# Hybrid network: RWKV mixing, differential attention, gated MLPs and two attention layers

A Trainium2 kernel in raw Bass, and a series of changes to it. Each change is traced through the code, then its result is given.

The program records one instruction queue per engine in an `Engine` object and replays the queues at the end; `do` returns a semaphore token for each counted instruction, and later calls wait on such tokens. `V` and `A` are linked, so each of their instructions waits for the engine's previous counted one, while `P` is not linked and waits only on the tokens it is given. The eight PSUM banks go round through `take` and `give`, and a bank comes back with the tokens of the instructions that evacuated it. The large projections multiply operands split into high and low float32r parts, with three matmuls per contraction step. The RWKV part runs two blocks of 128 tokens: for each `g` the unit loop fills `per[g]` with the matrices of heads `2 * i + g`, and three `step` calls and an output loop apply them to `VN` and `US`.

## The inputs

The reference program's inputs, by name, type and shape:

~~~text
x: float32 [1, 256, 1024]
p: float32 [1, 1, 256, 256]
norm_mix_g: float32 [1, 1024]
w_in: float32 [1, 1024, 5376]
rwkv_mu: float32 [1, 1792]
rwkv_w0: float32 [1, 512]
rwkv_w2: float32 [1, 64, 512]
rwkv_a0: float32 [1, 512]
rwkv_a2: float32 [1, 64, 512]
rwkv_g2: float32 [1, 128, 512]
rwkv_k_k: float32 [1, 512]
rwkv_k_a: float32 [1, 512]
rwkv_r_k: float32 [1, 8, 64]
rwkv_lnx_w: float32 [1, 512]
rwkv_lnx_b: float32 [1, 512]
lam_q1: float32 [1, 64]
lam_k1: float32 [1, 64]
lam_q2: float32 [1, 64]
lam_k2: float32 [1, 64]
diff_subln_g: float32 [1, 128]
w_proj_a: float32 [1, 512, 1024]
w_proj_b: float32 [1, 512, 1024]
w_out: float32 [1, 1024, 1024]
norm_mlp_g: float32 [1, 1024]
w_ff1: float32 [1, 1024, 4096]
w_ff2: float32 [1, 4096, 1024]
norm_ple_g: float32 [1, 1024]
w_ple: float32 [1, 256, 1024]
w_ple_gate: float32 [1, 1024, 1024]
final_norm_g: float32 [1024]
norm_ffn1_2: float32 [2, 1024]
ffn1_w_gate_2: float32 [2, 1024, 2816]
ffn1_w_up_2: float32 [2, 1024, 2816]
ffn1_w_down_2: float32 [2, 2816, 1024]
norm_mix_2: float32 [2, 1024]
w_in_ab_2: float32 [1, 1024, 3072]
g_q_b_2: float32 [1, 64]
g_k_b_2: float32 [1, 64]
w_in_cd_2: float32 [1, 1024, 3080]
b_f_2: float32 [1, 8]
g_q_c_2: float32 [1, 64]
g_k_c_2: float32 [1, 64]
g_q_d_2: float32 [1, 64]
g_k_d_2: float32 [1, 64]
w_out_2: float32 [2, 1024, 1024]
norm_ffn2_2: float32 [2, 1024]
ffn2_w_gate_2: float32 [2, 1024, 2816]
ffn2_w_up_2: float32 [2, 1024, 2816]
ffn2_w_down_2: float32 [2, 2816, 1024]
~~~

## The kernel

This version passes the check below. Parts that the changes do not touch are left out, as marked.

~~~python
import math
from contextlib import ExitStack
import numpy as np
import concourse.bass as bass
from concourse import mybir
F = mybir.dt.float32
R = mybir.dt.float32r
ALU = mybir.AluOpType
ACT = mybir.ActivationFunctionType
AX = mybir.AxisListType
S = 256
D = 1024
EPS = 1e-6
BIG = -1.0e30
GAMMA = math.exp(-0.5)
LN_SHIFT = 30.0 * math.log(2.0)
NRAW = 4
NSPL = 3
PIECE = 2048
def stream_plan():
    plan = []
    def cols(name, layer, kt, c0, n, w):
        for c in range(c0, c0 + n, w):
            plan.append((name, layer, 0, kt, c, w))
    def deep(name, layer, kt, c0, w=1024):
        per = PIECE // w
        for k in range(0, kt, per):
            plan.append((name, layer, k, per, c0, w))
# ... lines 29 to 38 left out
    deep("w_ple", 0, 2, 0)
    def ffn(n, layer):
        for c in range(0, 2816, 256):
            cols(f"ffn{n}_w_gate_2", layer, 8, c, 256, 256)
            cols(f"ffn{n}_w_up_2", layer, 8, c, 256, 256)
        deep(f"ffn{n}_w_down_2", layer, 22, 0)
# ... lines 45 to 61 left out
COLS = [("norm_mix_g", 8), ("rwkv_mu", 14), ("rwkv_w0", 4), ("rwkv_a0", 4), ("rwkv_k_k", 4), ("rwkv_k_a", 4),
        ("rwkv_r_k", 4), ("rwkv_lnx_w", 4), ("rwkv_lnx_b", 4), ("diff_subln_g", 1), ("norm_mlp_g", 8),
        ("norm_ple_g", 8), ("norm_ffn1_2", 16), ("norm_mix_2", 16), ("norm_ffn2_2", 16)]
def col_at():
    at, n = {}, 0
    for name, w in COLS:
        at[name] = n
        n += w
    return at, n
CONSTS = [("ident", 128), ("strict", 128), ("incl", 128), ("dgt", 128), ("dgn", 128), ("ofn", 128),
          ("bones", 128), ("ones128", 128), ("ntri", 128), ("nones", 128), ("caus", 384), ("dil", 384),
          ("ndist", 384), ("cos", 128), ("sin", 128), ("eps", 8)]
def const_at():
    at, n = {}, 0
    for name, w in CONSTS:
        at[name] = (n, w)
        n += w
    return at, n
def constants():
    at, n = const_at()
    c = np.zeros((128, n), np.float32)
    def put(name, a):
        o, w = at[name]
        c[:a.shape[0], o:o + w] = a.reshape(a.shape[0], w)
# ... lines 86 to 110 left out
    put("eps", np.tile(np.array([EPS, 64 * 1e-5, 1e-5, LN_SHIFT / 2, 1.0, 0, 0, 0]), (128, 1)))
    return c
ROWS = [("final_norm_g", 1024)]
SMALL = [("lam", 256), ("gq", 64), ("gqs", 64), ("gk", 64), ("gks", 64),
         ("gqd", 64), ("gqds", 64), ("gkd", 64), ("gkds", 64), ("gqc", 64), ("gkc", 64),
         ("w2a2", 512), ("g2", 512), ("wf", 64), ("bf", 1)]
def small_at():
    at, n = {}, 0
    for name, w in SMALL:
        at[name] = (n, w)
        n += w
    return at, n
class Engine:
    def __init__(self, sem, linked=False):
        self.sem = sem
        self.linked = linked
        self.n = 0
        self.q = []
        self.passed = {}
    def wait(self, *tokens):
        for t in tokens:
            if t is None:
                continue
            if isinstance(t, list):
                self.wait(*t)
                continue
            sem, value = t
            if self.passed.get(id(sem), 0) < value:
                self.passed[id(sem)] = value
                self.q.append((_wait, (sem, value), {}, None))
    def do(self, f, *a, w=(), inc=True, **k):
        self.wait(*w)
        if self.linked and self.n:
            self.wait((self.sem, self.n))
        self.q.append((f, a, k, (self.sem, 1) if inc else None))
        if inc:
            self.n += 1
            return (self.sem, self.n)
        return None
    def dma(self, out, in_, sem, w=()):
        self.wait(*w)
        self.q.append((_dma, (out, in_), {}, (sem, 16)))
    def replay(self, e):
        for f, a, k, inc in self.q:
            ins = f(e, *a, **k)
            if inc:
                ins.then_inc(inc[0], inc[1])
def _wait(e, sem, value):
    e.wait_ge(sem, value)
def _dma(e, out, in_):
    return e.dma_start(out, in_)
def bc(ap, dim, n):
    shape = list(ap.shape)
    shape[dim] = n
    return ap.broadcast_to(shape)
def act(e, out, in_, func, **k):
    return e.activation(out, in_, func, **k)
def mm(e, out, a, b, start, stop):
    return e.matmul(out, a, b, start=start, stop=stop)
def tr(e, out, a, ident):
    return e.transpose(out, a, ident)
def cp(e, out, a):
    return e.tensor_copy(out, a)
def acopy(e, out, a):
    return e.copy(out, a)
def ts(e, out, a, s1, s2, op0, op1=None):
    if op1 is None:
        return e.tensor_scalar(out, a, s1, None, op0)
    return e.tensor_scalar(out, a, s1, s2, op0, op1)
def tt(e, out, a, b, op):
    return e.tensor_tensor(out, a, b, op)
def stt(e, out, a, s, b, op0, op1):
    return e.scalar_tensor_tensor(out=out, in0=a, scalar=s, in1=b, op0=op0, op1=op1)
def ttr(e, out, a, b, op0, op1, init, acc):
    return e.tensor_tensor_reduce(out, a, b, 1.0, init, op0, op1, acc)
def red(e, out, a, op):
    return e.tensor_reduce(out, a, AX.X, op)
def rcp(e, out, a):
    return e.reciprocal(out, a)
def scan(e, out, d0, d1, init, op0, op1):
    return e.tensor_tensor_scan(out, d0, d1, init, op0, op1)
def mset(e, out, v):
    return e.memset(out, v)
def program(nc, ws, xin, pin, colsin, constin, smallin, rowin, out):
    plan = stream_plan()
    CA, NCOL = col_at()
    KA, NK = const_at()
    SA, NS_ = small_at()
    with ExitStack() as ctx:
        def sem(name):
            return ctx.enter_context(nc.semaphore(name))
        P = Engine(sem("s_pe"))
        V = Engine(sem("s_dve"), linked=True)
        A = Engine(sem("s_act"), linked=True)
        G = Engine(sem("s_pool"))
        SP = Engine(sem("s_sp"))
# ... lines 207 to 212 left out
        def at(name, shape, dt, offset):
            return nc.alloc_sbuf_tensor_at(name, shape, dt, offset=offset)
        def fixed(name, shape, dt=F):
            size = 4 * int(np.prod(shape[1:]))
            t = at(name, shape, dt, top[0])
            top[0] += (size + 31) // 32 * 32
            return t
# ... lines 220 to 222 left out
        X = fixed("X", [128, 2, D])
        HH = fixed("HH", [128, 8, S], R)
        HL = fixed("HL", [128, 8, S], R)
# ... lines 226 to 233 left out
            def __init__(self, start=0):
                self.p = arena0 + start
            def __call__(self, shape, dt=F):
                size = 4 * int(np.prod(shape[1:]))
                names[0] += 1
                t = at(f"a{names[0]}", shape, dt, self.p)
                self.p += (size + 31) // 32 * 32
                assert self.p <= arena_end, (self.p - arena0, arena_end - arena0)
                return t
            def here(self):
                return self.p - arena0
        banks = [ctx.enter_context(nc.psum_tensor(f"ps{i}", [128, 512], F)) for i in range(8)]
        free = [(i, []) for i in range(8)]
        def take():
            return free.pop(0)
        def give(i, tokens):
            free.append((i, list(tokens)))
        def K(name, rows=128):
            o, w = KA[name]
            return const[0:rows, o:o + w]
        def SM(name, r0=0, r1=128):
            o, w = SA[name]
            return small[r0:r1, o:o + w]
        def col(name, i=0):
            o = CA[name] + i
            return cols[:, o:o + 1]
        ident = K("ident")
        def cK(name, i):
            o, _ = KA[name]
            return const[:, o + i:o + i + 1]
        eps6, epsgn, epssub, lnsh, one1 = [cK("eps", i) for i in range(5)]
        SP.dma(X[:, :, :], xin, s_const)
        SP.dma(cols[:, :], colsin, s_const)
        SP.dma(const[:, :], constin, s_const)
        SP.dma(small[:, :], smallin, s_const)
        t_const = (s_const, 64)
        raw_tok = {}
        spl_tok = {}
# ... lines 272 to 307 left out
        def done(tok):
            cursor[0] += 1
            split(tok)
        def mm3(o, ah, al, bh, bl, start, stop):
            P.do(mm, o, ah, bh, start, False, inc=False)
            P.do(mm, o, ah, bl, False, False, inc=False)
            return P.do(mm, o, al, bh, False, stop, inc=stop)
        def proj_t(name, layer, c, sh, sl, w, nk, deps, evac):
            wh, wl = piece(name, layer, 0, c)
            P.wait(*deps)
            got = []
            for j in range(0, w, 256):
                b, fr = take()
                P.wait(fr)
                o = banks[b][:, :].rearrange("p (a n) -> p a n", a=2)
                for u in range(2):
                    for k in range(nk):
                        a, z = j + 128 * u, j + 128 * u + 128
                        t = mm3(o[:, u, :], wh[:, k, a:z], wl[:, k, a:z], sh[:, k, :], sl[:, k, :],
                                k == 0, k == nk - 1)
                got.append((b, o, c + j, t))
            done(got[-1][3])
            for b, o, cc, t in got:
                give(b, evac(o, cc, t))
        def proj_n(name, layer, kts, c, width, sh, sl, deps, evac):
            per = PIECE // width
            nh = width // 512
            bk = [take() for _ in range(2 * nh)]
            for n, k0 in enumerate(range(0, kts, per)):
                wh, wl = piece(name, layer, k0, c)
                P.wait(*deps)
                if n == 0:
                    for _, fr in bk:
                        P.wait(fr)
                for k in range(per):
                    for b in range(2):
                        last = k0 + k == kts - 1
                        for h in range(nh):
                            o = banks[bk[nh * b + h][0]][:, :]
                            ah = sh[:, k0 + k, 128 * b:128 * b + 128]
                            al = sl[:, k0 + k, 128 * b:128 * b + 128]
                            P.do(mm, o, ah, wh[:, k, 512 * h:512 * h + 512], k0 + k == 0, False, inc=False)
                            P.do(mm, o, ah, wl[:, k, 512 * h:512 * h + 512], False, False, inc=False)
                            t = P.do(mm, o, al, wh[:, k, 512 * h:512 * h + 512], False, last)
                done(t)
            for b in range(2):
                for h in range(nh):
                    i = bk[nh * b + h][0]
                    give(i, evac(banks[i][:, :], b, h, t))
        xt = [[t_const], [t_const]]
        h_free = [None]
        def rms_stat(src_tok, scratch):
            ta = A.do(act, scratch[:, 0, :], X[:, 0, :], ACT.Square, accum_out=st[:, 0:1],
                      w=[src_tok[0], t_const])
            tv = V.do(ttr, scratch[:, 1, :], X[:, 1, :], X[:, 1, :], ALU.mult, ALU.add, 0.0, st[:, 1:2],
                      w=[src_tok[1], t_const])
            t1 = A.do(act, st[:, 2:4], st[:, 0:2], ACT.Ln, scale=1.0 / D, bias=eps6, w=[ta, tv])
            return A.do(act, st[:, 4:6], st[:, 2:4], ACT.Exp, scale=-0.5, w=[t1])
        def norm_t(gname, gi, ar):
            xs = ar([128, 2, D])
            tr_ = rms_stat(xt, xs)
            sc = []
            sc.append(V.do(ts, xs[:, 0, :], X[:, 0, :], st[:, 4:5], None, ALU.mult, w=[tr_]))
            sc.append(A.do(act, xs[:, 1, :], X[:, 1, :], ACT.Copy, scale=st[:, 5:6], w=[tr_]))
            toks = []
            for m in range(4):
                b, fr = take()
                P.wait(fr, *sc)
                o = banks[b][:, :].rearrange("p (a n) -> p a n", a=2)
                for u in range(2):
                    for q in range(2):
                        c = 2 * m + u
                        t = P.do(tr, o[:, u, 128 * q:128 * q + 128], xs[:, q, 128 * c:128 * c + 128], ident,
                                 inc=(u == 1 and q == 1))
                rd = []
                for u in range(2):
                    c = 2 * m + u
                    ta = A.do(act, HH[:, c, :], o[:, u, :], ACT.Copy, scale=col(gname, gi + c),
                              w=[t, h_free[0]])
                    rd.append(ta)
                for u in range(2):
                    c = 2 * m + u
                    g = col(gname, gi + c)
                    tv = V.do(stt, HL[:, c, :], o[:, u, :], g, HH[:, c, :].bitcast(F), ALU.mult, ALU.subtract,
                              w=[ta, h_free[0]])
                    rd.append(tv)
                give(b, rd)
                toks += rd
            return toks
        def x_add(factor=1.0):
            new = [[], []]
            def evac(o, b, h, t):
                xb = X[:, b, 512 * h:512 * h + 512]
                tv = V.do(stt, xb, o, factor, xb, ALU.mult, ALU.add, w=[t, xt[b]])
                new[b].append(tv)
                return [tv]
            return evac, new
        ar = Arena()
        hdep = norm_t("norm_mix_g", 0, Arena(0))
        C = ar([128, 14, S])
        ub = [ar([128, 2, S + 1]) for _ in range(2)]
        dtmp = ar([128, 2, S])
        tz = []
        for i in range(2):
            tz.append(V.do(mset, ub[i][:, :, 0:1], 0.0, w=[hdep]))
        low = ar.here()
        c_tok = {}
        u_free = [None, None]
        def shift_evac(o, c, t):
            i = (c // 256) % 2
            ta = A.do(acopy, ub[i][:, :, 1:S + 1], o, w=[t, tz[i], u_free[i], hdep])
            td = V.do(tt, dtmp[:, :, :], ub[i][:, :, 0:S], ub[i][:, :, 1:S + 1], ALU.subtract, w=[ta])
            for u in range(2):
                n = c // 128 + u
                tv = V.do(stt, C[:, n, :], dtmp[:, u, :], col("rwkv_mu", n), ub[i][:, u, 1:S + 1],
                          ALU.mult, ALU.add, w=[td])
                c_tok[n] = tv
            u_free[i] = tv
            return [ta]
        for c in range(0, 1792, 256):
            proj_t("w_in", 0, c, HH, HL, 256, 8, hdep, shift_evac)
        rT, kT, vT = C[:, 0:4, :], C[:, 4:8, :], C[:, 8:12, :]
        ctall = [c_tok[n] for n in range(14)]
        AR = ar([128, 4, 2, 2, 128])
        BT = ar([128, 4, 2, 128])
        KT = ar([128, 4, 2, 128])
        BON = ar([128, 4, S])
        VN = ar([128, 2, 512])
        keep = ar.here()
        sw = ar([128, 4, S])
        cum = ar([128, 4, 2, 128])
        EP = ar([128, 4, 2, 128])
        aa = ar([128, 4, S])
        sg = C[:, 13, :]
        t12 = A.do(act, C[0:64, 12, :], C[0:64, 12, :], ACT.Tanh, w=[ctall])
        tsg = A.do(act, sg, sg, ACT.Sigmoid, w=[ctall])
        a_tok, w_tok = [], []
        for c2 in range(2):
            bw, fw = take()
            ba, fa = take()
            P.wait(fw, fa, t12, ctall, t_const)
            for u in range(2):
                c = 2 * c2 + u
                o = slice(256 * u, 256 * u + 256)
                w_ = SM("w2a2")[:, 128 * c:128 * c + 128]
                P.do(mm, banks[bw][:, o], w_[0:64, :], C[0:64, 12, :], True, True, inc=False)
                t = P.do(mm, banks[ba][:, o], w_[64:128, :], C[64:128, 12, :], True, True)
            for u in range(2):
                c = 2 * c2 + u
                o = slice(256 * u, 256 * u + 256)
                w_tok.append(A.do(act, sw[:, c, :], banks[bw][:, o], ACT.Sigmoid, bias=col("rwkv_w0", c), w=[t]))
                a_tok.append(A.do(act, aa[:, c, :], banks[ba][:, o], ACT.Sigmoid, bias=col("rwkv_a0", c), w=[t]))
            give(bw, w_tok[-2:])
            give(ba, a_tok[-2:])
        sw4 = sw[:, :, :].rearrange("p c (b n) -> p c b n", b=2)
        ones = K("ones128")
        tcs = []
        for c in range(4):
            for b in range(2):
                tcs.append(V.do(scan, cum[:, c, b, :], ones, sw4[:, c, b, :], 0.0, ALU.mult, ALU.add,
                                w=[w_tok[c], t_const]))
        mid = st[:, 16:24].rearrange("p (c b o) -> p c b o", c=4, b=2)
        tm = V.do(cp, mid, cum[:, :, :, 63:64], w=[tcs])
# ... lines 471 to 509 left out
        for c in range(4):
            t1 = V.do(stt, sq[:, c, :], rT[:, c, :], col("rwkv_r_k", c), kT[:, c, :], ALU.mult, ALU.mult,
                      w=[tk2, tkk])
            b, fr = take()
            t2 = P.do(mm, banks[b][:, 0:256], K("bones"), sq[:, c, :], True, True, w=[fr, t1])
            tbon = V.do(tt, BON[:, c, :], banks[b][:, 0:256], vT[:, c, :], ALU.mult, w=[t2])
            give(b, [tbon])
        tvn = []
        for q in range(2):
            b, fr = take()
            P.wait(fr)
            for c in range(4):
                t = P.do(tr, banks[b][:, 128 * c:128 * c + 128], vT[:, c, 128 * q:128 * q + 128], ident,
                         inc=(c == 3))
            tvn.append(A.do(acopy, VN[:, q, :], banks[b][:, :], w=[t]))
            give(b, [tvn[-1]])
        u_start = [tbon, tkap, tbeta, talpha, trho, tin, tvn]
        uar = Arena(keep)
        BKN = uar([128, 2, 512])
        tbk = []
        for n, src in enumerate((BT, KT)):
            b, fr = take()
            P.wait(fr, tbeta, tkap)
            for c in range(4):
                t = P.do(tr, banks[b][:, 128 * c:128 * c + 128], src[:, c, 0, :], ident, inc=(c == 3))
            tbk.append(A.do(acopy, BKN[:, n, :], banks[b][:, :], w=[t, u_start]))
            give(b, [tbk[-1]])
        per = [[uar([128, 4, 128]) for _ in range(5)] for _ in range(2)]
        c_ar = Arena(0)
        d_ar = Arena(14 * 4 * S)
# ... lines 540 to 542 left out
        US = uar([128, 2, 512])
        SS = uar([128, 4, 64])
        YT = BT[:, :, :, :].rearrange("p c b n -> p c (b n)")
        assert c_ar.here() <= 13 * 4 * S
        def bm(name):
            return bc(K(name).rearrange("p (o n) -> p o n", o=1), 1, 4)
        def b4(i):
            return banks[i][:, :].rearrange("p (u n) -> p u n", u=4)
        t_state = None
        prev = [u_start, u_start]
        ty = []
        for blk in range(2):
            uses = []
            for g in range(2):
                RBT, AKT, RKT, X8, Y1 = per[g]
                T0, T1, T2, T3, T4, T5, T6 = tmp[g]
                sb = []
                b1, f1 = take()
                b2, f2 = take()
                b3, f3 = take()
                b4_, f4 = take()
                b5, f5 = take()
                P.wait(f1, f2, f3, f4, f5, u_start)
                for i in range(4):
                    c, p0 = i, 64 * g
                    al = AR[p0:p0 + 64, c, blk, 0, :]
                    rh = AR[p0:p0 + 64, c, blk, 1, :]
                    be = BT[p0:p0 + 64, c, blk, :]
                    ka = KT[p0:p0 + 64, c, blk, :]
                    for bb, l, r in ((b1, be, al), (b2, al, be), (b3, be, rh), (b4_, ka, al), (b5, ka, rh)):
                        t = P.do(mm, banks[bb][:, 128 * i:128 * i + 128], l, r, True, True, inc=(i == 3))
# ... lines 574 to 588 left out
                def prod(l, r, deps):
                    b, fr = take()
                    P.wait(fr, *deps)
                    for i in range(4):
                        t = P.do(mm, banks[b][:, 128 * i:128 * i + 128], l[:, i, :], r[:, i, :], True, True,
                                 inc=(i == 3))
                    return b, t
                def to(eng, dst, bt, extra=None, more=()):
                    b, t = bt
                    if extra is not None:
                        k = V.do(tt, dst[:, :, :], b4(b), extra, ALU.add, w=[t, *more])
                    elif eng is A:
                        k = A.do(acopy, dst[:, :, :], b4(b), w=[t, *more])
                    else:
                        k = V.do(cp, dst[:, :, :], b4(b), w=[t, *more])
                    give(b, [k])
                    return k
# ... lines 606 to 630 left out
                y4 = to(V, T5, p13, bm("ident"), [p8[1], x8])
                p14 = prod(T3, T5, [y4])
                y2 = to(V, T6, p14, T5[:, :, :], [y4, p7[1]])
                p15 = prod(T0, T6, [y2])
                y1 = to(V, Y1, p15, T6[:, :, :], [y2])
                uses.append((rb, ak, rk, x8, y1))
            def heads(k, g):
                return US[:, k, :].rearrange("p (i g d) -> p g i d", g=2, d=64)[:, g, :, :]
            def step(k, dst, first):
                tk = []
                for g in range(2):
                    b, fr = take()
                    P.wait(fr, tvn if first else tu)
                    for i in range(4):
                        h = 2 * i + g
                        P.wait(uses[g][k[1]])
                        o = banks[b][:, 64 * i:64 * i + 64]
                        if first:
                            t = P.do(mm, o, per[g][k[0]][:, i, :], VN[:, blk, 64 * h:64 * h + 64], True, blk == 0)
                            if blk == 1:
                                P.wait(t_state)
                                t = P.do(mm, o, AR[64 * g:64 * g + 64, i, 1, 0, :], SS[64 * g:64 * g + 64, i, :],
                                         False, True)
                        else:
                            t = P.do(mm, o, per[g][k[0]][:, i, :], US[:, 1 - dst, 64 * h:64 * h + 64], True, True)
                    k_ = A.do(acopy, heads(dst, g), banks[b][:, 0:256].rearrange("p (i d) -> p i d", i=4),
                              w=[t, ty])
                    give(b, [k_])
                    tk.append(k_)
                return tk
            tu = None
            tu = step((1, 1), 1, True)
            tu = step((3, 3), 0, False)
            tu = step((4, 4), 1, False)
            b, fr = take()
            P.wait(fr, tu)
            for h in range(8):
                g, i = h % 2, h // 2
                P.wait(uses[g][0], uses[g][2])
                p0 = 64 * (h % 2)
                o = banks[b][p0:p0 + 64, 128 * (h // 2):128 * (h // 2) + 128]
                P.do(mm, o, US[:, 1, 64 * h:64 * h + 64], per[g][0][:, i, :], True, False, inc=False)
                t = P.do(mm, o, VN[:, blk, 64 * h:64 * h + 64], per[g][2][:, i, :], False, blk == 0)
                if blk == 1:
                    t = P.do(mm, o, SS[p0:p0 + 64, h // 2, :], AR[p0:p0 + 64, h // 2, 1, 1, :], False, True)
            y = A.do(acopy, YT[:, :, 128 * blk:128 * blk + 128], b4(b), w=[t])
            give(b, [y])
            ty.append(y)
            if blk == 0:
                b, fr = take()
                P.wait(fr, tbk)
                for h in range(8):
                    p0 = 64 * (h % 2)
                    o = banks[b][p0:p0 + 64, 64 * (h // 2):64 * (h // 2) + 64]
                    P.do(mm, o, BKN[:, 0, 64 * h:64 * h + 64], US[:, 1, 64 * h:64 * h + 64], True, False, inc=False)
                    t = P.do(mm, o, BKN[:, 1, 64 * h:64 * h + 64], VN[:, 0, 64 * h:64 * h + 64], False, True)
                t_state = []
                for c in range(4):
                    t_state.append(V.do(ts, SS[:, c, :], banks[b][:, 64 * c:64 * c + 64], st[:, 32 + c:33 + c],
                                        st[:, 24 + 2 * c + 1:24 + 2 * c + 2], ALU.mult, ALU.mult,
                                        w=[t, tem, tend]))
                give(b, t_state)
                prev = [[t], [t]]
        far = Arena(keep)
        m1 = far([128, 4, S])
        m2 = far([128, 4, S])
        assert far.here() <= keep + 4 * (2 * 512 + 10 * 512)
        oaH = Arena(0)([128, 4, S], R)
        oaL = Arena(4 * 1024)([128, 4, S], R)
        oa_tok = []
        for c in range(4):
            ta = A.do(act, m2[:, c, :], YT[:, c, :], ACT.Square, w=[ty, t])
            b, fr = take()
            P.do(mm, banks[b][:, 0:256], K("bones"), YT[:, c, :], True, True, w=[fr, ty], inc=False)
            t1 = P.do(mm, banks[b][:, 256:512], K("bones"), m2[:, c, :], True, True, w=[ta])
            t2 = V.do(ts, m1[:, c, :], banks[b][:, 0:256], 1.0 / 64, None, ALU.mult, w=[t1, t])
# ... lines 707 to 711 left out
            t5 = V.do(tt, m1[:, c, :], YT[:, c, :], m1[:, c, :], ALU.subtract, w=[t3])
            t6 = A.do(act, m2[:, c, :], m2[:, c, :], ACT.Ln, bias=epsgn, w=[t4])
            t6 = A.do(act, m2[:, c, :], m2[:, c, :], ACT.Exp, scale=-0.5, w=[t6])
            t7 = V.do(tt, m1[:, c, :], m1[:, c, :], m2[:, c, :], ALU.mult, w=[t5, t6])
            t8 = V.do(ts, m1[:, c, :], m1[:, c, :], col("rwkv_lnx_w", c), col("rwkv_lnx_b", c), ALU.mult, ALU.add,
                      w=[t7])
            t9 = V.do(tt, m1[:, c, :], m1[:, c, :], BON[:, c, :], ALU.add, w=[t8, tbon])
            b, fr = take()
            t1 = P.do(mm, banks[b][:, 0:256], SM("g2")[:, 128 * c:128 * c + 128], sg, True, True, w=[fr, tsg])
            t10 = V.do(tt, m1[:, c, :], m1[:, c, :], banks[b][:, 0:256], ALU.mult, w=[t9, t1])
            give(b, [t10])
            th = A.do(acopy, oaH[:, c, :], m1[:, c, :], w=[t10, t])
            tl_ = V.do(tt, oaL[:, c, :], m1[:, c, :], oaH[:, c, :].bitcast(F), ALU.subtract, w=[th, t])
            oa_tok += [th, tl_]
        dar = Arena(8 * 1024)
        obH = dar([128, 4, S], R)
        obL = dar([128, 4, S], R)
        qT = dar([128, 4, S])
        kTt = dar([128, 4, S])
        vN = dar([128, 2, 512])
        base_dep = oa_tok
        q_tok, k_tok, v_tok = [], [], []
        def diff_evac(o, c, t):
            n = (c - 1792) // 128
            if n < 4:
                k = A.do(act, qT[:, n:n + 2, :], o, ACT.Copy, scale=0.125, w=[t, base_dep])
                q_tok.append(k)
            else:
                k = V.do(cp, kTt[:, n - 4:n - 2, :], o, w=[t, base_dep])
                k_tok.append(k)
            return [k]
        for c in range(1792, 2816, 256):
            proj_t("w_in", 0, c, HH, HL, 256, 8, hdep, diff_evac)
        def v_evac(o, b, h, t):
            k = A.do(acopy, vN[:, b, :], o, w=[t, base_dep])
            v_tok.append(k)
            return [k]
        proj_n("w_in", 0, 8, 2816, 512, HH, HL, hdep, v_evac)
        lamv = st[:, 40:48]
        lj = dar([128, 64])
        tl1 = V.do(ttr, lj[:, :], SM("lam")[:, 0:64], SM("lam")[:, 64:128], ALU.mult, ALU.add, 0.0, st[:, 40:41],
                   w=[t_const, base_dep])
        tl2 = V.do(ttr, lj[:, :], SM("lam")[:, 128:192], SM("lam")[:, 192:256], ALU.mult, ALU.add, 0.0,
                   st[:, 41:42], w=[tl1])
        tl3 = A.do(act, st[:, 42:44], st[:, 40:42], ACT.Exp, w=[tl1, tl2])
        tl4 = V.do(tt, st[:, 44:45], st[:, 42:43], st[:, 43:44], ALU.subtract, w=[tl3])
        t_nlam = V.do(ts, st[:, 45:46], st[:, 44:45], 0.2, -1.0, ALU.add, ALU.mult, w=[tl4])
        def soft(qa, ka, bias, E, sc, deps, e_free):
            b, fr = take()
            P.wait(fr, *deps)
            P.do(mm, banks[b][:, 0:128], qa[:, 0:128], ka[:, 0:128], True, True, inc=False)
            t = P.do(mm, banks[b][:, 128:384], qa[:, 128:256], ka[:, 0:256], True, True)
            r0 = V.do(ttr, E[:, 0:128], banks[b][:, 0:128], bias[:, 0:128], ALU.add, ALU.max, -3.0e38,
                      sc[:, 0:1], w=[t, e_free])
            r1 = V.do(ttr, E[:, 128:384], banks[b][:, 128:384], bias[:, 128:384], ALU.add, ALU.max, -3.0e38,
                      sc[:, 1:2], w=[t, e_free])
            give(b, [r0, r1])
# ... lines 769 to 780 left out
        def pv(o, v0, v1, ET):
            P.do(mm, o, v0, ET[:, 0:256], True, False, inc=False)
            return P.do(mm, o[:, 128:256], v1, ET[:, 256:384], False, True)
# ... lines 784 to 787 left out
        AB = dar([128, 4, 384])
# ... lines 789 to 792 left out
        for h in range(4):
# ... lines 794 to 818 left out
            t3 = P.do(mm, banks[b][:, 0:256], K("ones128"), sqd[j][:, :], True, True, w=[fr, t2])
            t4 = A.do(act, sqd[j][:, :], banks[b][:, 0:256], ACT.Ln, scale=1.0 / 128, bias=epssub, w=[t3])
            give(b, [t4])
            t5 = A.do(act, sqd[j][:, :], sqd[j][:, :], ACT.Exp, scale=-0.5, w=[t4])
            t6 = V.do(tt, oT[j][:, :], oT[j][:, :], sqd[j][:, :], ALU.mult, w=[t1, t5])
            t7 = V.do(ts, oT[j][:, :], oT[j][:, :], col("diff_subln_g"), 0.8, ALU.mult, ALU.mult, w=[t6])
            th = A.do(acopy, obH[:, h, :], oT[j][:, :], w=[t7, base_dep])
            tl_ = V.do(tt, obL[:, h, :], oT[j][:, :], obH[:, h, :].bitcast(F), ALU.subtract, w=[th])
            of[j] = tl_
            ob_tok += [th, tl_]
        gar = Arena(16 * 1024)
        gT = gar([128, 16, S])
        mH = gar([128, 8, S], R)
        mL = gar([128, 8, S], R)
        mt = gar([128, 8, S])
        g_tok = []
        def gate_evac(o, c, t):
            n = (c - 3328) // 128
            k = A.do(act, gT[:, n:n + 2, :], o, ACT.Sigmoid, w=[t, ob_tok])
            g_tok.append(k)
            return [k]
# ... lines 840 to 843 left out
        def pa_evac(o, c, t):
            n = c // 128
            ma[n] = V.do(tt, mt[:, n:n + 2, :], o, gT[:, n:n + 2, :], ALU.mult, w=[t, g_tok])
            return [ma[n]]
# ... lines 848 to 850 left out
        def pb_evac(o, c, t):
            n = c // 128
            t1 = V.do(tt, gT[:, 8 + n:10 + n, :], o, gT[:, 8 + n:10 + n, :], ALU.mult, w=[t, g_tok])
            t2 = V.do(tt, mt[:, n:n + 2, :], mt[:, n:n + 2, :], gT[:, 8 + n:10 + n, :], ALU.add, w=[t1, ma[n]])
            t3 = A.do(acopy, mH[:, n:n + 2, :], mt[:, n:n + 2, :], w=[t2])
            t4 = V.do(tt, mL[:, n:n + 2, :], mt[:, n:n + 2, :], mH[:, n:n + 2, :].bitcast(F), ALU.subtract,
                      w=[t3])
            m_tok.extend([t3, t4])
            return [t1]
        for c in range(0, 1024, 512):
            proj_t("w_proj_b", 0, c, obH, obL, 512, 4, ob_tok, pb_evac)
        ev, new = x_add()
        proj_n("w_out", 0, 8, 0, 1024, mH, mL, m_tok, ev)
        xt[0], xt[1] = new
        def ff_bufs(n):
            a = Arena(0)
            return a([128, n, S], R), a([128, n, S], R), a
        def last_pe():
            return (P.sem, P.n)
        hdep = norm_t("norm_mlp_g", 0, Arena(0))
        sH, sL, fa = ff_bufs(32)
        rl = [fa([128, 2, S]) for _ in range(2)]
        f_tok = []
        rf = [None, None]
# ... lines 875 to 885 left out
        for c in range(0, 4096, 256):
            proj_t("w_ff1", 0, c, HH, HL, 256, 8, hdep, relu_evac)
        h_free[0] = last_pe()
        ev, new = x_add()
        proj_n("w_ff2", 0, 32, 0, 1024, sH, sL, f_tok, ev)
        xt[0], xt[1] = new
        pe_done = last_pe()
        V.wait(pe_done)
        A.wait(pe_done)
        hdep = norm_t("norm_ple_g", 0, Arena(0))
        par = Arena(8 * 1024)
        pr = par([128, 2, S])
        pH = par([128, 2, S], R)
# ... lines 899 to 903 left out
        SP.dma(frow[:, :], rowin, s_row, w=[pe_done])
        th = A.do(acopy, pH[:, :, :], pr[:, :, :], w=[(s_p, 16)])
        tl_ = V.do(tt, pL[:, :, :], pr[:, :, :], pH[:, :, :].bitcast(F), ALU.subtract, w=[th])
        sgtok = {}
        def sg_evac(o, b, h, t):
            k = A.do(act, sgt[:, b, 512 * h:512 * h + 512], o, ACT.Sigmoid, w=[t])
            sgtok[b, h] = k
            return [k]
# ... lines 912 to 914 left out
        def ple_evac(o, b, h, t):
            g = sgt[:, b, 512 * h:512 * h + 512]
            xb = X[:, b, 512 * h:512 * h + 512]
            t1 = V.do(tt, g, o, g, ALU.mult, w=[t, sgtok[b, h]])
            t2 = V.do(tt, xb, xb, g, ALU.add, w=[t1, xt[b]])
            new[b].append(t2)
            return [t1]
# ... lines 922 to 925 left out
        for b in range(2):
            t = V.do(stt, X[:, b, :], X[:, b, :], st[:, 4 + b:5 + b], frow[:, :], ALU.mult, ALU.mult,
                     w=[tr_, (s_row, 16)])
            xt[b] = [t]
        def swiglu(n, layer):
            nonlocal hdep
            d0 = last_pe()
            V.wait(d0)
            A.wait(d0)
            hdep = norm_t(f"norm_ffn{n}_2", 8 * layer, Arena(0))
            d1 = list(hdep)
            aH, aL, fa_ = ff_bufs(22)
            sgm = [fa_([128, 2, S]) for _ in range(2)]
            gfr = [None, None]
            toks = []
            held = {}
            def g_evac(o, c, t):
                j = (c // 256) % 2
                t1 = A.do(act, sgm[j][:, :, :], o, ACT.Sigmoid, w=[t, gfr[j], d1])
                t2 = V.do(tt, sgm[j][:, :, :], o, sgm[j][:, :, :], ALU.mult, w=[t1])
                held[c] = t2
                return [t1, t2]
            def u_evac(o, c, t):
                j = (c // 256) % 2
                m = c // 128
                t1 = V.do(tt, sgm[j][:, :, :], o, sgm[j][:, :, :], ALU.mult, w=[t, held[c]])
                t2 = A.do(acopy, aH[:, m:m + 2, :], sgm[j][:, :, :], w=[t1, d1])
                t3 = V.do(tt, aL[:, m:m + 2, :], sgm[j][:, :, :], aH[:, m:m + 2, :].bitcast(F), ALU.subtract,
                          w=[t2, d1])
                gfr[j] = t3
                toks.extend([t2, t3])
                return [t1]
            for c in range(0, 2816, 256):
                proj_t(f"ffn{n}_w_gate_2", layer, c, HH, HL, 256, 8, hdep, g_evac)
                proj_t(f"ffn{n}_w_up_2", layer, c, HH, HL, 256, 8, hdep, u_evac)
            h_free[0] = last_pe()
            e_, new_ = x_add(0.5)
            proj_n(f"ffn{n}_w_down_2", layer, 22, 0, 1024, aH, aL, toks, e_)
            xt[0], xt[1] = new_
        def qk_norm(o, b, t, g, gs, dst, dtok, w8, scale, deps, wfree):
            sqb, qn, q2 = w8
            r3 = o.rearrange("p (h d) -> p h d", h=8)
# ... lines 968 to 977 left out
            def tab(x):
                return bc(x.rearrange("p (o d) -> p o d", o=1), 1, 8)
# ... lines 980 to 988 left out
            for c in range(4):
                tp = P.do(tr, banks[bb][:, 128 * c:128 * c + 128], qn[:, 128 * c:128 * c + 128], ident,
                          inc=(c == 3))
            k = A.do(act, dst[:, :, 128 * b:128 * b + 128], b4(bb), ACT.Copy, scale=scale, w=[tp, deps])
            give(bb, [k])
            dtok.append(k)
            return [t1, t4], tp
        def rope_tabs(ar_, gname, gsname, deps):
# ... lines 997 to 1000 left out
            for b in range(2):
                V.do(tt, g[:, b, :], c_[:, b, :], SM(gname), ALU.mult, w=deps)
                t = V.do(tt, gs[:, b, :], s_[:, b, :], SM(gsname), ALU.mult)
            return g, gs, t
        def attention(layer):
            nonlocal hdep
            d0 = last_pe()
            V.wait(d0)
            A.wait(d0)
            hdep = norm_t("norm_mix_2", 8 * layer, Arena(0))
            a_ = Arena(0)
            mH_ = a_([128, 8, S], R)
            mL_ = a_([128, 8, S], R)
            Q = a_([128, 8, S])
            KK = a_([128, 8, S])
            VV = a_([128, 2, D])
# ... lines 1017 to 1021 left out
            if layer == 0:
                def a_evac(dst, tk, c0, scale):
                    def f(o, c, t):
                        n = (c - c0) // 128
                        k = A.do(act, dst[:, n:n + 2, :], o, ACT.Copy, scale=scale, w=[t, hdep])
                        tk.append(k)
                        return [k]
                    return f
# ... lines 1030 to 1045 left out
                def q_evac(o, b, h, t):
                    ga = SM("gqc") if g is None and dst is Q else SM("gkc") if g is None else g[:, b, :]
                    rd, tp = qk_norm(o, b, t, ga, None if gs is None else gs[:, b, :], dst[:, n0:n0 + 4, :], tk,
                                     w8[0], scale, [hdep, tg, tg2], wf[0])
                    wf[0] = tp
                    return rd
                proj_n(wn, 0, 8, c, 512, HH, HL, hdep, q_evac)
            def vv_evac(o, b, h, t):
                k = A.do(acopy, VV[:, b, 512 * h:512 * h + 512], o, w=[t, hdep])
                vtok.append(k)
                return [k]
            proj_n(wn, 0, 8, 2048, 1024, HH, HL, hdep, vv_evac)
            ctok = []
            if layer == 1:
# ... lines 1060 to 1070 left out
                z, e = cf[:, 0, :], cf[:, 1, :]
                t1 = V.do(ts, z, o, SM("bf", 0, 8), None, ALU.add, w=[t])
                give(b, [t1])
                t2 = A.do(act, e, z, ACT.Abs, w=[t1])
                t3 = A.do(act, e, e, ACT.Exp, scale=-1.0, w=[t2])
                t3 = A.do(act, e, e, ACT.Ln, bias=one1[0:8, :], w=[t3])
                t4 = V.do(stt, z, z, 0.0, e, ALU.min, ALU.subtract, w=[t3])
                t5 = V.do(scan, e, bc(K("ones128", 8)[:, 0:1], 1, 256), z, 0.0, ALU.mult, ALU.add, w=[t4])
                t6 = V.do(ts, z, e, -1.0, None, ALU.mult, w=[t5])
                ctok = [t5, t6]
            h_free[0] = last_pe()
            Eb = [a_([128, 384]) for _ in range(3)]
            ETb = [a_([128, 384]) for _ in range(2)]
            ef_, etf_ = [None] * 3, [None] * 2
            mtok = []
            def o_evac(h, b, t):
                m = h // 2
                k1 = A.do(acopy, mH_[:, m, :], banks[b][:, 0:256], w=[t, hdep])
                k2 = V.do(tt, mL_[:, m, :], banks[b][:, 0:256], mH_[:, m, :].bitcast(F), ALU.subtract, w=[k1])
                give(b, [k1, k2])
                mtok.extend([k1, k2])
            n_ = 0
            ob = None
            for h in range(16):
                m, p0 = h // 2, 64 * (h % 2)
                qa, ka = Q[p0:p0 + 64, m, :], KK[p0:p0 + 64, m, :]
                i, j = h % 3, h % 2
                if h % 2 == 0:
# ... lines 1099 to 1125 left out
                else:
                    bias = K("dil") if (layer == 1 and h >= 8) else K("caus")
                    sc = st[:, 48 + 8 * i:56 + 8 * i]
                    if layer == 1 and h < 8:
# ... lines 1130 to 1141 left out
                        E = Eb[i]
# ... lines 1143 to 1148 left out
                        e0 = A.do(act, E[:, 0:128], E[:, 0:128], ACT.Exp, bias=sc[:, 2:3],
                                  accum_out=sc[:, 4:5], w=[nm])
                        e1 = A.do(act, E[:, 128:384], E[:, 128:384], ACT.Exp, bias=sc[:, 3:4],
                                  accum_out=sc[:, 5:6], w=[nm])
                        rr_ = V.do(rcp, sc[:, 6:8], sc[:, 4:6], w=[e0, e1])
                    else:
                        rr_ = soft(qa, ka, bias, Eb[i], sc, [qtok, ktok], [ef_[i]])
                    n0 = V.do(ts, Eb[i][:, 0:128], Eb[i][:, 0:128], sc[:, 6:7], None, ALU.mult, w=[rr_])
                    n1 = V.do(ts, Eb[i][:, 128:384], Eb[i][:, 128:384], sc[:, 7:8], None, ALU.mult, w=[rr_])
# ... lines 1158 to 1160 left out
                P.wait(et, vtok)
                o = banks[ob[0]][p0:p0 + 64, 0:256]
                t = pv(o, VV[:, 0, 64 * h:64 * h + 64], VV[:, 1, 64 * h:64 * h + 64], ETb[j])
                etf_[j] = t
                if h % 2 == 1:
                    o_evac(h, ob[0], t)
            e_, new_ = x_add()
            proj_n("w_out_2", layer, 8, 0, 1024, mH_, mL_, mtok, e_)
            xt[0], xt[1] = new_
        for layer in range(2):
            swiglu(1, layer)
            attention(layer)
            swiglu(2, layer)
# ... lines 1174 to 1177 left out
        def _(e):
            SP.replay(e)
        @block.gpsimd
        def _(e):
            G.replay(e)
        @block.scalar
        def _(e):
            A.replay(e)
        @block.vector
        def _(e):
            V.replay(e)
        @block.tensor
        def _(e):
            P.replay(e)
def kernel(**inputs):
# ... lines 1193 to 1204 left out
    def put(name, v, r0=0):
        o, w = SA[name]
        v = v.reshape(-1, w)
        small[r0:r0 + (128 if v.shape[0] == 1 else v.shape[0]), o:o + w] = v
# ... lines 1209 to 1229 left out
    aps = [nc.dram_tensor(n, v.shape, mybir.dt.from_np(v.dtype), kind="ExternalInput").ap()
           for n, v in arrays.items()]
    out = nc.dram_tensor("out", (128, 2, D), F, kind="ExternalOutput").ap()
# ... lines 1233 to 1237 left out
~~~

## The check

Each version is built for the chip and then run in the instruction-level simulator with its race detector on. The run must end, and the outputs must be finite and agree with the reference within bounds. A version can fail by a data race (a PSUM bank conflict among them), a semaphore race, a deadlock, NaN or inf, wrong values, a read of memory that it has not written, or a refusal by the build. The simulator fills memory that was never written with NaN and refuses most reads of bytes that still belong to an earlier tile.

## Change 1, to the kernel above

~~~diff
--- before.py
+++ after.py
@@ -442,23 +442,15 @@
         t12 = A.do(act, C[0:64, 12, :], C[0:64, 12, :], ACT.Tanh, w=[ctall])
         tsg = A.do(act, sg, sg, ACT.Sigmoid, w=[ctall])
         a_tok, w_tok = [], []
-        for c2 in range(2):
-            bw, fw = take()
-            ba, fa = take()
-            P.wait(fw, fa, t12, ctall, t_const)
-            for u in range(2):
-                c = 2 * c2 + u
-                o = slice(256 * u, 256 * u + 256)
-                w_ = SM("w2a2")[:, 128 * c:128 * c + 128]
-                P.do(mm, banks[bw][:, o], w_[0:64, :], C[0:64, 12, :], True, True, inc=False)
-                t = P.do(mm, banks[ba][:, o], w_[64:128, :], C[64:128, 12, :], True, True)
-            for u in range(2):
-                c = 2 * c2 + u
-                o = slice(256 * u, 256 * u + 256)
-                w_tok.append(A.do(act, sw[:, c, :], banks[bw][:, o], ACT.Sigmoid, bias=col("rwkv_w0", c), w=[t]))
-                a_tok.append(A.do(act, aa[:, c, :], banks[ba][:, o], ACT.Sigmoid, bias=col("rwkv_a0", c), w=[t]))
-            give(bw, w_tok[-2:])
-            give(ba, a_tok[-2:])
+        for c in range(4):
+            b, fr = take()
+            P.wait(fr, t12, ctall, t_const)
+            o = banks[b]
+            P.do(mm, o[:, 0:256], SM("w2a2", 0, 64)[:, 128 * c:128 * c + 128], C[0:64, 12, :], True, True, inc=False)
+            t = P.do(mm, o[:, 256:512], SM("w2a2", 64, 128)[:, 128 * c:128 * c + 128], C[64:128, 12, :], True, True)
+            w_tok.append(A.do(act, sw[:, c, :], o[:, 0:256], ACT.Sigmoid, bias=col("rwkv_w0", c), w=[t]))
+            a_tok.append(A.do(act, aa[:, c, :], o[:, 256:512], ACT.Sigmoid, bias=col("rwkv_a0", c), w=[t]))
+            give(b, [w_tok[-1], a_tok[-1]])
         sw4 = sw[:, :, :].rearrange("p c (b n) -> p c b n", b=2)
         ones = K("ones128")
         tcs = []
@@ -564,7 +556,8 @@
                 b5, f5 = take()
                 P.wait(f1, f2, f3, f4, f5, u_start)
                 for i in range(4):
-                    c, p0 = i, 64 * g
+                    h = 4 * g + i
+                    c, p0 = h // 2, 64 * (h % 2)
                     al = AR[p0:p0 + 64, c, blk, 0, :]
                     rh = AR[p0:p0 + 64, c, blk, 1, :]
                     be = BT[p0:p0 + 64, c, blk, :]
@@ -634,38 +627,41 @@
                 p15 = prod(T0, T6, [y2])
                 y1 = to(V, Y1, p15, T6[:, :, :], [y2])
                 uses.append((rb, ak, rk, x8, y1))
-            def heads(k, g):
-                return US[:, k, :].rearrange("p (i g d) -> p g i d", g=2, d=64)[:, g, :, :]
-            def step(k, dst, first):
-                tk = []
-                for g in range(2):
-                    b, fr = take()
-                    P.wait(fr, tvn if first else tu)
-                    for i in range(4):
-                        h = 2 * i + g
-                        P.wait(uses[g][k[1]])
-                        o = banks[b][:, 64 * i:64 * i + 64]
-                        if first:
-                            t = P.do(mm, o, per[g][k[0]][:, i, :], VN[:, blk, 64 * h:64 * h + 64], True, blk == 0)
-                            if blk == 1:
-                                P.wait(t_state)
-                                t = P.do(mm, o, AR[64 * g:64 * g + 64, i, 1, 0, :], SS[64 * g:64 * g + 64, i, :],
-                                         False, True)
-                        else:
-                            t = P.do(mm, o, per[g][k[0]][:, i, :], US[:, 1 - dst, 64 * h:64 * h + 64], True, True)
-                    k_ = A.do(acopy, heads(dst, g), banks[b][:, 0:256].rearrange("p (i d) -> p i d", i=4),
-                              w=[t, ty])
-                    give(b, [k_])
-                    tk.append(k_)
-                return tk
-            tu = None
-            tu = step((1, 1), 1, True)
-            tu = step((3, 3), 0, False)
-            tu = step((4, 4), 1, False)
+            b, fr = take()
+            P.wait(fr, tvn)
+            for h in range(8):
+                g, i = h // 4, h % 4
+                P.wait(uses[g][1])
+                o = banks[b][:, 64 * h:64 * h + 64]
+                t = P.do(mm, o, per[g][1][:, i, :], VN[:, blk, 64 * h:64 * h + 64], True, blk == 0)
+                if blk == 1:
+                    P.wait(t_state)
+                    p0 = 64 * (h % 2)
+                    t = P.do(mm, o, AR[p0:p0 + 64, h // 2, 1, 0, :], SS[p0:p0 + 64, h // 2, :], False, True)
+            tu = A.do(acopy, US[:, 1, :], banks[b][:, :], w=[t, ty])
+            give(b, [tu])
             b, fr = take()
             P.wait(fr, tu)
             for h in range(8):
-                g, i = h % 2, h // 2
+                g, i = h // 4, h % 4
+                P.wait(uses[g][3])
+                t = P.do(mm, banks[b][:, 64 * h:64 * h + 64], per[g][3][:, i, :], US[:, 1, 64 * h:64 * h + 64],
+                         True, True)
+            tu = A.do(acopy, US[:, 0, :], banks[b][:, :], w=[t, ty])
+            give(b, [tu])
+            b, fr = take()
+            P.wait(fr, tu)
+            for h in range(8):
+                g, i = h // 4, h % 4
+                P.wait(uses[g][4])
+                t = P.do(mm, banks[b][:, 64 * h:64 * h + 64], per[g][4][:, i, :], US[:, 0, 64 * h:64 * h + 64],
+                         True, True)
+            tu = A.do(acopy, US[:, 1, :], banks[b][:, :], w=[t])
+            give(b, [tu])
+            b, fr = take()
+            P.wait(fr, tu)
+            for h in range(8):
+                g, i = h // 4, h % 4
                 P.wait(uses[g][0], uses[g][2])
                 p0 = 64 * (h % 2)
                 o = banks[b][p0:p0 + 64, 128 * (h // 2):128 * (h // 2) + 128]
~~~

The change puts the `w2a2` products of one `c` into a single bank, regroups the eight heads as `h = 4 * g + i`, and replaces `step` with three written-out passes over `US`. Two things are to be checked: whether matmuls reading partitions 0-63 and 64-127 never write one bank's same quadrants at the same time, and whether every reader of `per[g]` and `US` uses that head order.

For every `c` one `take()` supplies one bank. The product into `o[:, 0:256]` has its stationary operand `SM("w2a2", 0, 64)` at SBUF partitions 0-63, and the one into `o[:, 256:512]` has `SM("w2a2", 64, 128)` at 64-127. Both stationary slices are 128 columns wide, so both products write partitions 0-127 of that bank. The first is queued with `inc=False` and `P` is not linked, so no wait stands between them. The Trainium skill, page "PSUM — Partial Sum Buffer", states that unordered TensorE writes from different row tiles of one tiling mode into one bank and quadrant collide; disjoint columns do not help. The race is met at `c = 0`.

The unit loop has the same fault, since `p0 = 64 * (h % 2)` alternates with `i` inside each of its five banks, but its matmuls are queued later.

On head order, the unit loop fills `per[g]` for `h = 4 * g + i`, all four reading loops use `g, i = h // 4, h % 4`, and `US` columns start at `64 * h`. That place holds; the first does not.

Verdict: it fails with a data race.

Result: the version failed with a data race.

~~~text
PsumBankConflict: PSUM bank conflict (core 0): PE WRITE(ps3) and the earlier PE WRITE(ps3) both use PSUM bank 3, partitions 0-31, and nothing orders them: the earlier instruction is PE instruction #353 and engine PE is only synchronized with PE instructions through #352. PSUM collision: two Tensor Engine matmuls from different row tiles (stationary operands at SBUF partitions 0 and 64, tiling mode 64x128) write the same PSUM bank quadrant (partitions 0-127 and 0-127) without ordering. The PE array runs different row tiles of one tiling mode concurrently; on trn2 this is NRT error 1004 (PSUM_COLLISION) at 4 or more fp32 columns per matmul and silently wrong sums at 1-2 columns. Order the two with a semaphore wait, or put them on different banks. (neuron-cc's scheduler fences such pairs, in a pass concourse does not run; Tile serializes the accesses to each PSUM bank.)
[cut]
~~~

## Change 2, to the kernel above

~~~diff
--- before.py
+++ after.py
@@ -564,7 +564,8 @@
                 b5, f5 = take()
                 P.wait(f1, f2, f3, f4, f5, u_start)
                 for i in range(4):
-                    c, p0 = i, 64 * g
+                    h = 4 * g + i
+                    c, p0 = h // 2, 64 * (h % 2)
                     al = AR[p0:p0 + 64, c, blk, 0, :]
                     rh = AR[p0:p0 + 64, c, blk, 1, :]
                     be = BT[p0:p0 + 64, c, blk, :]
~~~

The change makes the unit loop choose its slices of `AR`, `BT` and `KT` by `h = 4 * g + i` instead of by `i` and `g` directly. Two things are to be checked: whether the matmuls of one bank, now at both values of `p0`, can share that bank, and whether `per[g][k][:, i, :]` belongs to the head that `step` and the output loop pair with it.

For `g = 0` the loop gives `h` = 0, 1, 2, 3, so `p0` = 0, 64, 0, 64. Each `i` issues five matmuls, one per bank, into columns `128 * i`. Their stationary operands are 64-partition slices at `p0`, each 128 columns wide, so every output covers partitions 0-127. The only wait, `P.wait(f1, f2, f3, f4, f5, u_start)`, stands before the loop, and `inc=(i == 3)` counts nothing until the last round. So bank `b1` is written from the row tile at partition 0 when `i = 0` and from the one at 64 when `i = 1`, with four matmuls to other banks between but no semaphore wait. The Trainium skill, page "PSUM — Partial Sum Buffer", leaves ordering such writes to software. This is a race at `blk = 0`, `g = 0`.

The pairing is wrong too. `step` uses `h = 2 * i + g`, and the output loop `g, i = h % 2, h // 2`. At `g = 0`, `i = 1` the slot holds head 1 and is used for head 2; only heads 0 and 7 agree. Values are compared after the run ends, so the race is met first.

Verdict: it fails with a data race.

Result: the version failed with a data race.

~~~text
PsumBankConflict: PSUM bank conflict (core 0): PE WRITE(ps3) and the earlier PE WRITE(ps3) both use PSUM bank 3, partitions 0-31, and nothing orders them: the earlier instruction is PE instruction #385 and engine PE is only synchronized with PE instructions through #376. PSUM collision: two Tensor Engine matmuls from different row tiles (stationary operands at SBUF partitions 0 and 64, tiling mode 64x128) write the same PSUM bank quadrant (partitions 0-127 and 0-127) without ordering. The PE array runs different row tiles of one tiling mode concurrently; on trn2 this is NRT error 1004 (PSUM_COLLISION) at 4 or more fp32 columns per matmul and silently wrong sums at 1-2 columns. Order the two with a semaphore wait, or put them on different banks. (neuron-cc's scheduler fences such pairs, in a pass concourse does not run; Tile serializes the accesses to each PSUM bank.)
[cut]
~~~

## Change 3, to the kernel above

~~~diff
--- before.py
+++ after.py
@@ -665,7 +665,25 @@
             b, fr = take()
             P.wait(fr, tu)
             for h in range(8):
-                g, i = h % 2, h // 2
+                g, i = h // 4, h % 4
+                P.wait(uses[g][3])
+                t = P.do(mm, banks[b][:, 64 * h:64 * h + 64], per[g][3][:, i, :], US[:, 1, 64 * h:64 * h + 64],
+                         True, True)
+            tu = A.do(acopy, US[:, 0, :], banks[b][:, :], w=[t, ty])
+            give(b, [tu])
+            b, fr = take()
+            P.wait(fr, tu)
+            for h in range(8):
+                g, i = h // 4, h % 4
+                P.wait(uses[g][4])
+                t = P.do(mm, banks[b][:, 64 * h:64 * h + 64], per[g][4][:, i, :], US[:, 0, 64 * h:64 * h + 64],
+                         True, True)
+            tu = A.do(acopy, US[:, 1, :], banks[b][:, :], w=[t])
+            give(b, [tu])
+            b, fr = take()
+            P.wait(fr, tu)
+            for h in range(8):
+                g, i = h // 4, h % 4
                 P.wait(uses[g][0], uses[g][2])
                 p0 = 64 * (h % 2)
                 o = banks[b][p0:p0 + 64, 128 * (h // 2):128 * (h // 2) + 128]
~~~

The change inserts two more passes over `US`, with `per[g][3]` and `per[g][4]`, after the three `step` calls, and indexes heads there and in the output loop by `h // 4, h % 4`. Two things are to be checked: whether that index selects the head for which the unit loop filled `per[g]`, and whether `US[:, 1, :]` has each factor applied as often as the solve requires.

The unit loop still has `c, p0 = i, 64 * g`, so `per[g][k][:, i, :]` belongs to head `2 * i + g`. The inserted passes and the output loop read it with `g, i = h // 4, h % 4`. For `h` = 1 that is `g = 0`, `i = 1`, the slot of head 2; `h` = 2, 3, 4, 5, 6 reach heads 4, 6, 1, 3, 5. Only 0 and 7 match. The output loop thus multiplies `US[:, 1, 64 * h:64 * h + 64]` and the `VN` columns of head `h` by another head's `per[g][0]` and `per[g][2]`, in six heads out of eight.

The three `step` calls already leave in `US[:, 1, :]` the result with `per[g][3]` and then `per[g][4]` applied once each, under `h = 2 * i + g`. The new passes read that result, apply `per[g][3]` into `US[:, 0, :]` and `per[g][4]` back into `US[:, 1, :]`, so each factor acts twice, the second time mostly with a wrong head. At `blk == 0` the same `US[:, 1, :]` also feeds `SS`, so the error enters the second block through the state. `YT`, and everything computed from it, holds wrong values.

Verdict: it gives wrong values.

Result: the version gave wrong values.

~~~text
output 0 (1, 256, 1024): relative error 1.240e+00 (under 2e-2 is asked for); farthest at (0, 191, 878): 57.34385681152344 for -80.39173126220703
~~~
